# A change to a kernel

A Trainium2 kernel in raw Bass. Each change is traced through the code before it is run; then its result is given, and at the end why.

## The inputs

From the reference program:

~~~python
D_MODEL = 1024
BATCH = 1
SEQ = 256
DEPTH = 2
D_FF = 3 * D_MODEL
FFN_CONV = 3
N_BRANCH = 3
LRU_WIDTH = D_MODEL // 2
LRU_BLOCKS = 8
LRU_BLOCK_DIM = LRU_WIDTH // LRU_BLOCKS
LRU_CONV = 4
LRU_C = 8.0
DIFF_HEADS = 4
DIFF_HEAD_DIM = D_MODEL // 16
DIFF_WIDTH = DIFF_HEADS * 2 * DIFF_HEAD_DIM
ROT_DIM = DIFF_HEAD_DIM // 4
ROPE_THETA = 500000.0
Q_BLOCK = 128
RWKV_HEAD_DIM = 64
RWKV_WIDTH = D_MODEL // 2
RWKV_HEADS = RWKV_WIDTH // RWKV_HEAD_DIM
DECAY_LORA = 64
AAA_LORA = 64
GATE_LORA = 128
MV_LORA = 32
RWKV_COLS = 3 * RWKV_WIDTH + DECAY_LORA + AAA_LORA + GATE_LORA
NORM_EPS = 1e-6
SUBLN_EPS = 1e-5
GN_EPS = 64e-5
O_LX = N_BRANCH * D_MODEL
O_LY = O_LX + LRU_WIDTH
O_Q = O_LY + LRU_WIDTH
O_K = O_Q + DIFF_WIDTH
O_V = O_K + DIFF_WIDTH
O_RW = O_V + DIFF_WIDTH
IN_COLS = O_RW + RWKV_COLS
kernel_name = "hybrid_rglru_diffattn_rwkv7_adaln_block"
~~~

The reference program's inputs, by name, type and shape:

~~~text
x: float32 [1, 256, 1024]
c: float32 [1, 1024]
positions: int32 [1, 256]
w_mod: float32 [2, 1024, 6144]
b_mod: float32 [2, 6144]
norm1_g: float32 [2, 1024]
norm2_g: float32 [2, 1024]
final_g: float32 [1024]
w_in: float32 [2, 1024, 7424]
w_merge_a: float32 [2, 512, 1024]
w_merge_b: float32 [2, 512, 1024]
w_merge_c: float32 [2, 512, 1024]
w_out: float32 [2, 1024, 1024]
lru_conv_w: float32 [2, 4, 512]
lru_conv_b: float32 [2, 512]
lru_wa: float32 [2, 8, 64, 64]
lru_ba: float32 [2, 8, 64]
lru_wx: float32 [2, 8, 64, 64]
lru_bx: float32 [2, 8, 64]
lru_lambda: float32 [2, 512]
diff_lq1: float32 [2, 64]
diff_lk1: float32 [2, 64]
diff_lq2: float32 [2, 64]
diff_lk2: float32 [2, 64]
diff_subln_g: float32 [2, 128]
rwkv_mu: float32 [2, 1792]
rwkv_w0: float32 [2, 512]
rwkv_w2: float32 [2, 64, 512]
rwkv_a0: float32 [2, 512]
rwkv_a2: float32 [2, 64, 512]
rwkv_g2: float32 [2, 128, 512]
rwkv_kk: float32 [2, 512]
rwkv_ka: float32 [2, 512]
rwkv_rk: float32 [2, 8, 64]
rwkv_lnx_g: float32 [2, 512]
rwkv_lnx_b: float32 [2, 512]
rwkv_v0: float32 [1, 512]
rwkv_v1: float32 [1, 1024, 32]
rwkv_v2: float32 [1, 32, 512]
rwkv_vmu: float32 [1, 32]
ffn_up: float32 [2, 1024, 6144]
ffn_conv_w: float32 [2, 3, 6144]
ffn_conv_b: float32 [2, 6144]
ffn_down: float32 [2, 3072, 1024]
~~~

## The kernel

This version passes the check below. Parts that the changes do not touch are left out, as marked.

~~~python
import math
from contextlib import ExitStack
import numpy as np
import concourse.bass as bass
from concourse import mybir
ALU = mybir.AluOpType
ACT = mybir.ActivationFunctionType
F32 = mybir.dt.float32
F32R = mybir.dt.float32r
I32 = mybir.dt.int32
AX_X = mybir.AxisListType.X
P = 128
D = 1024
S = 256
L = 2
KT = D // P
W = 512
WT = W // P
FT = 3 * D // P
CH = 64
NCH = S // CH
RW, LR, AT, GA, MG, OU, UP, DN, PAIRS = 0, 7, 11, 17, 29, 35, 39, 63, 75
MLP = PAIRS - UP
FIRST = 16
# ... lines 25 to 29 left out
COL, NP = {}, 0
for _n, _w in _NAMES:
    COL[_n] = NP
    NP += _w
(IDENT, BLOCKS, M_LOW, M_UP, M_UPI, M_L1, M_U1, M_U2, M_U4, M_U8, M_U16, M_U32, ROT) = range(13)
# ... lines 35 to 39 left out
WL, WG, WA, WX = 0, 512, 1024, 1536
# ... lines 41 to 62 left out
EMPTIED = _emptied()
# ... lines 64 to 72 left out
        for kind in ("m", "x", "xt"):
# ... lines 74 to 83 left out
def trunk_kernel(nc, wmain, wmod, small, v1v2, params, consts, lqk, x_t, positions, y_t):
    ctx = ExitStack()
    with ctx:
        def sb(name, shape, dt=F32):
            return ctx.enter_context(nc.sbuf_tensor(name, shape, dt))
        def sem(name):
            return ctx.enter_context(nc.semaphore(name))
# ... lines 91 to 93 left out
        mring = sb("mring", [P, 2, D])
        macc = sb("macc", [P, D])
        C = sb("C", [P, NC_])
        PR = sb("PR", [P, L, NP])
        PH = sb("PH", [P, L, 20])
        SW = sb("SW", [P, 2048])
# ... lines 100 to 104 left out
        R = sb("R", [P, 24, S])
# ... lines 106 to 117 left out
        TK = sb("TK", [P, 16, S])
# ... lines 119 to 125 left out
        mod = sb("mod", [P, 12, KT])
        Acol = sb("Acol", [P, KT])
        ones = sb("ones", [P, P])
        sm = sb("sm", [P, 80])
        CSIL, NLAM, N8, SUBG, ONE1 = 0, 8, 10, 18, 20
# ... lines 131 to 133 left out
        ps = ctx.enter_context(nc.psum_tensor("ps", [P, 8, 512], F32))
# ... lines 135 to 138 left out
        ZX, XC, LRA, LRI = TK[:, 0:4, :], TK[:, 4:8, :], TK[:, 8:12, :], TK[:, 12:16, :]
        QK, VR = R[:, 0:8, :], R[:, 8:12, :]
        VF = R[:, 0:4, :]
        AVT = R[:, 12:16, :].rearrange("p a b -> p (a b)").rearrange("p (t w) -> p t w", t=2)
# ... lines 143 to 161 left out
        def mat(i):
            return C[:, i * P:(i + 1) * P]
        def col(l, name, i=0, n=1):
            return PR[:, l, COL[name] + i:COL[name] + i + n]
# ... lines 166 to 173 left out
        def duo(b):
            return ps[:, b, :].rearrange("p (t s) -> p t s", t=2)
        s_w = [sem(f"pair_landed{i}") for i in range(SLOTS)]
        s_m = [sem(f"mod_block_landed{i}") for i in range(2)]
# ... lines 178 to 182 left out
        bank_free = [sem(f"bank_free{i}") for i in range(4)]
        pre_act, pre_dve = sem("preamble_act"), sem("preamble_dve")
        bd_zero = sem("block_diagonals_zeroed")
        mod_used, mod_mm, mod_ready = sem("mod_block_used"), sem("mod_summed"), sem("mod_ready")
        x_sq, x_ss, x_rt = sem("x_squared"), sem("x_summed"), sem("x_rooted")
        h_pre, h_ready = sem("h_scaled"), sem("h_ready")
        step = sem("dve_step")
        astep = sem("act_step")
        zr_up = sem("rwkv_raw_ready")
        lora_z, lora_t, lora_mm, lora_act = sem("lora_shifted"), sem("lora_activated"), sem("lora_products"), sem("lora_read")
        zv_up, zv_ready, vf_moved, v_ready = sem("value_lora_up"), sem("value_lora_shifted"), sem("v_first_moved"), sem("v_ready")
        kk_raw, kk_sq, kk_mm, kk_rt = sem("kk_raw"), sem("kk_squared"), sem("kk_summed"), sem("kk_rooted")
        kk_used = sem("kk_root_used")
        rk_ready, bon_mm, bon_ready = sem("bonus_terms"), sem("bonus_summed"), sem("bonus_ready")
        cc_ready, cm_ready, exps = sem("log_decay_ready"), sem("log_decay_before_ready"), sem("decay_exps")
        feat = sem("rwkv_operands_ready")
        lr_up, xc_ready, lr_mm, lr_act = sem("lru_inputs_ready"), sem("lru_conv_ready"), sem("lru_gates_summed"), sem("lru_gates_ready")
        la_ready, la_act, lq_ready, lq_rt = sem("lru_log_a"), sem("lru_exps"), sem("lru_var"), sem("lru_root")
        ya_ready = sem("ya_ready")
        at_up, rot_mm, rope_mul, qk_ready = sem("qkv_ready"), sem("rotated"), sem("rotated_read"), sem("qk_ready")
        avt_mm, avt_ev = sem("v_turned"), sem("v_by_position")
# ... lines 204 to 209 left out
        t_mm, t_ev, t_init, w1_mm, w1_ev = (sem("solve_products"), sem("solve_read"), sem("solve_begun"),
# ... lines 211 to 215 left out
        gn_mm, gn_c, gn_sq, gn_rt, yc_ready = (sem("norm_summed"), sem("centred"), sem("centred_squared"),
# ... lines 217 to 224 left out
        n_step, n_astep = [0], [0]
        def tick(n):
            n[0] += 1
            return 1
        block = ctx.enter_context(nc.Block())
        @block.sync
        def _(sp):
# ... lines 232 to 275 left out
        def _(pool):
            pool.memset(SW[:, WA:WA + 2 * W], 0.0).then_inc(bd_zero, 1)
            pool.memset(sm[:, ONE1:ONE1 + 1], 1.0).then_inc(bd_zero, 1)
# ... lines 279 to 282 left out
            def mod_blocks(a, b):
                for n in range(a, b):
                    if n >= FIRST + 2:
# ... lines 286 to 296 stand in the diff
                        if tt:
                            pool.wait_ge(t_mm, base + step_no("n", par, 0) + 1)
                        pool.tensor_tensor(Tm[:, par], Nm[:, par], over(mat(M_L1), 4), ALU.mult).then_inc(t_init, 1)
                        pool.wait_ge(t_init, 6 * (2 * l + tt) + 3 * par + 1)
                        pool.tensor_tensor(Tm[:, par], Tm[:, par], over(mat(IDENT), 4), ALU.add).then_inc(t_init, 1)
# ... lines 302 to 316 stand in the diff
                    g = PAIRS * l + MG + 2 + n // 2
                    b = banks_of(g)[n % 2]
                    pool.wait_ge(bank_free[b], EMPTIED[g][b] + 1)
                    if n >= 4:
                        pool.wait_ge(mg_ready, 8 * l + n - 3)
# ... lines 322 to 330 stand in the diff
            act.wait_ge(s_pr, 16)
            act.wait_ge(bd_zero, 6)
            A(sm[:, CSIL:CSIL + 8], PR[:, 0, COL["cc"]:COL["cc"] + 8], ACT.Tanh, scale=0.5).then_inc(pre_act, 1)
            def squares(n):
                for m in range(KT):
                    if n:
                        g = PAIRS * ((n - 1) // 2) + (OU if n % 2 else PAIRS - 4) + m // 2
                        act.wait_ge(bank_free[g % 4], EMPTIED[g][g % 4] + 1)
# ... lines 339 to 361 left out
            for l in range(L):
# ... lines 363 to 381 left out
                base = 10 * l
# ... lines 383 to 420 left out
                for k in range(AT, AT + 6):
                    if l and k == AT:
                        act.wait_ge(v_ready, 2)
# ... lines 424 to 438 stand in the diff
                    while gates_out[0] < done:
                        k = GA + gates_out[0]
                        g = PAIRS * l + k
# ... lines 442 to 444 left out
                        A(G[:, 2 * (k - GA):2 * (k - GA) + 2, :], duo(g % 4), ACT.Tanh, scale=0.5).then_inc(bank_free[g % 4], 1)
# ... lines 446 to 560 left out
        def _(dve):
            V = nc.vector
            def after():
                dve.wait_ge(step, n_step[0])
# ... lines 565 to 572 left out
            def derived():
# ... lines 574 to 605 left out
                for n in range(L):
# ... lines 607 to 612 left out
                    V.tensor_scalar(sm[:, SUBG + n:SUBG + n + 1], col(n, "sub"), 1.0 - lambda_init(n), None, ALU.mult).then_inc(step, tick(n_step))
# ... lines 614 to 618 left out
                    V.tensor_scalar(sm[:, N8 + 4 * n:N8 + 4 * n + 4], sm[:, N8 + 4 * n:N8 + 4 * n + 4], -4.0, None,
# ... lines 620 to 634 stand in the diff
                    dve.wait_ge(s_first[n // 2], 16)
                    block = first_blocks(n // 2)[:, n % 2, :]
                else:
                    dve.wait_ge(s_m[n % 2], 16 * ((n - FIRST) // 2 + 1))
                    block = mring[:, n % 2, :]
                if kt == 0:
                    if u:
                        dve.wait_ge(mod_mm, u)
                    V.tensor_scalar(macc[:, :], block, sm[:, CSIL:CSIL + 1], None, ALU.mult).then_inc(mod_used, 1)
                else:
                    dve.wait_ge(mod_used, n)
                    V.scalar_tensor_tensor(macc[:, :], block, sm[:, CSIL + kt:CSIL + kt + 1], macc[:, :],
                                           ALU.mult, ALU.add).then_inc(mod_used, 1)
            def mod_vector(u):
                dve.wait_ge(mod_mm, u + 1)
                lay = 0 if u < 6 else 1
                V.tensor_tensor(mod[:, u, :], ps[:, 7, 0:8], col(lay, "bmod", 8 * (u % 6), 8), ALU.add).then_inc(mod_ready, 1)
            def mod_unit(u):
                for kt in range(8):
                    mod_block(8 * u + kt)
                mod_vector(u)
            mod_unit(0)
# ... lines 657 to 663 stand in the diff
                if u is None:
                    A_ = gain
                else:
                    dve.wait_ge(mod_ready, u + 1)
                    V.scalar_tensor_tensor(Acol[:, :], mod[:, u, :], 1.0, gain, ALU.add, ALU.mult).then_inc(step, tick(n_step))
# ... lines 669 to 683 left out
            for l in range(L):
                norm(2 * l, col(l, "n1g", 0, 8), 0 if l == 0 else 6)
                if l == 0:
# ... lines 687 to 694 stand in the diff
                shift(G[:, 2:6, :], K_, 4, l, 2)
                after()
                for j in range(4):
# ... lines 698 to 705 stand in the diff
                after()
                for j in range(4):
                    V.tensor_tensor_scan(CUM[:, j, :], C[:, RESET:RESET + S], LD[:, j, :], 0.0, ALU.mult, ALU.add).then_inc(step, tick(n_step))
                for k in (3, 4):
# ... lines 710 to 717 stand in the diff
                V.tensor_copy(mids, cum4[:, :, CH // 2 - 1]).then_inc(step, tick(n_step))
# ... lines 719 to 724 left out
                for j in range(4):
                    V.tensor_scalar(BON[:, j, :], AB[:, j, :], -1.0, col(l, "ka", j), ALU.add, ALU.mult).then_inc(step, tick(n_step))
# ... lines 727 to 734 stand in the diff
                if l:
                    dve.wait_ge(vf_moved, 1)
                shift(G[:, 10:14, :], V_, 4, l, 10)
                after()
                for j in range(4):
                    V.scalar_tensor_tensor(BON[:, j, :], R_[:, j, :], col(l, "rk", j), K_[:, j, :], ALU.mult, ALU.mult).then_inc(rk_ready, 1)
                if l:
                    dve.wait_ge(zv_up, 2)
                    zv, zd = RT[0:32, :], Acol
                    V.tensor_tensor(YB[0:32, 2, 1:S], zv[:, 0:S - 1], zv[:, 1:S], ALU.subtract).then_inc(step, tick(n_step))
                    V.tensor_scalar(YB[0:32, 2, 0:1], zv[:, 0:1], -1.0, None, ALU.mult).then_inc(step, tick(n_step))
                    after()
                    V.scalar_tensor_tensor(YB[0:32, 2, :], YB[0:32, 2, :], PR[0:32, l, COL["vmu"]:COL["vmu"] + 1], zv,
# ... lines 748 to 751 left out
                    after()
# ... lines 753 to 761 stand in the diff
                V.reciprocal(E[:, :, :], E[:, :, :]).then_inc(step, tick(n_step))
# ... lines 763 to 770 left out
                for b in range(2):
                    V.tensor_tensor(BON[:, 2 * b:2 * b + 2, :], duo(6 + b), V_[:, 2 * b:2 * b + 2, :], ALU.mult).then_inc(bon_ready, 1)
# ... lines 773 to 776 left out
                after()
# ... lines 778 to 785 stand in the diff
                    dve.wait_ge(rot_mm, 4 * l + b + 1)
                    tmp = R[:, 16 + 2 * b:18 + 2 * b, :]
                    qk = QK[:, 2 * b:2 * b + 2, :]
                    V.tensor_tensor(tmp, duo(4 + b), over(SIN[:, :], 2), ALU.mult).then_inc(rope_mul, 1)
                    V.tensor_tensor(qk, qk, over(COS[:, :], 2), ALU.mult).then_inc(step, tick(n_step))
# ... lines 791 to 810 stand in the diff
                        if t != tt:
# ... lines 812 to 816 left out
                        else:
                            V.tensor_tensor(sc[:, c, h0:h0 + 2, :], duo(b), over(C[:, NEG0:NEG0 + 2 * P], 2), ALU.add).then_inc(sc_read, 1)
# ... lines 819 to 824 left out
                def weights(tt):
# ... lines 826 to 833 left out
                    after()
# ... lines 835 to 842 stand in the diff
                    V.tensor_scalar(LRA[:, j, :], LRA[:, j, :], 1.0, sm[:, N8 + 4 * l + j:N8 + 4 * l + j + 1], ALU.add, ALU.mult).then_inc(la_ready, 1)
                dve.wait_ge(lr_act, 8 * (l + 1))
                dve.wait_ge(xc_ready, 4 * (l + 1))
                V.scalar_tensor_tensor(XC, LRI, 1.0, XC, ALU.add, ALU.mult).then_inc(step, tick(n_step))
# ... lines 847 to 849 left out
                V.scalar_tensor_tensor(LRA, LRA, 1.0, ZX, ALU.add, ALU.mult).then_inc(lq_ready, 1)
                weights(0)
                dve.wait_ge(lq_rt, l + 1)
                V.scalar_tensor_tensor(LRI, LRA, 0.5, XC, ALU.mult, ALU.mult).then_inc(step, tick(n_step))
                after()
                for j in range(4):
                    V.tensor_tensor_scan(ZX[:, j, :], E[:, j, :], LRI[:, j, :], 0.0, ALU.mult, ALU.add).then_inc(step, tick(n_step))
                after()
                for k in (LR + 2, LR + 3):
                    g = PAIRS * l + k
                    dve.wait_ge(bank_free[g % 4], EMPTIED[g][g % 4] + 1)
# ... lines 861 to 878 stand in the diff
                            V.tensor_tensor(Mm[:, par], quad(b), over(mat(M_UP), 4), ALU.mult).then_inc(t_ev, 1)
                        elif kind == "n":
                            V.tensor_tensor(Nm[:, par], quad(b), over(mat(M_LOW), 4), ALU.mult).then_inc(t_ev, 1)
                        elif kind == "nt":
                            V.tensor_tensor(TTm[:, 2 * tt + par], quad(b), over(mat(M_U1), 4), ALU.mult).then_inc(t_ev, 1)
                        elif kind == "m":
                            V.tensor_tensor(Mm[:, par], quad(b), over(mat(LEVELS[v]), 4), ALU.mult).then_inc(t_ev, 1)
# ... lines 886 to 893 stand in the diff
                for n in range(8):
                    dst = (RKm if n % 2 == 0 else RBm)[:, n // 2]
                    dve.wait_ge(rb_mm, 8 * l + n + 1)
                    V.tensor_tensor(dst, quad(4 + n % 4), over(mat(M_UPI), 4), ALU.mult).then_inc(rb_ev, 1)
                for c in range(NCH):
                    tt, rows = c // 2, slice(64 * (c % 2), 64 * (c % 2) + 64)
                    if c:
                        dve.wait_ge(u_mm, 3 * l + c)
                        V.tensor_tensor(WY[rows, tt, :], ps[rows, 4, :], WY[rows, tt, :], ALU.add).then_inc(u_ready, 1)
# ... lines 903 to 926 left out
                for b in range(2):
                    dve.wait_ge(gn_mm, 4 * l + 1 + b)
                    o = AB[:, 2 * b:2 * b + 2, :]
                    V.scalar_tensor_tensor(o, duo(4 + b), -1.0 / 64, o, ALU.mult, ALU.add).then_inc(gn_c, 1)
# ... lines 931 to 933 left out
                for j in range(4):
                    V.tensor_scalar(AB[:, j, :], AB[:, j, :], col(l, "lng", j), col(l, "lnb", j), ALU.mult, ALU.add).then_inc(step, tick(n_step))
                after()
# ... lines 937 to 944 stand in the diff
                dve.wait_ge(mod_ready, u + 1)
                V.tensor_scalar(sm[:, FH:FH + 8], mod[:, u, :], 0.5, None, ALU.mult).then_inc(step, tick(n_step))
# ... lines 947 to 989 left out
                def hidden_low(i, q):
                    dve.wait_ge(gh_ready, i * 4 + (FT * l + q + 1))
                    V.tensor_tensor(GL[:, bass.ds(i * 4 + q, 1), :], TP[:, q % 2:q % 2 + 1, :],
                                    GH[:, bass.ds(i * 4 + q, 1), :].bitcast(F32), ALU.subtract).then_inc(g_ready, 1)
                def up_tile(i, q, first=False):
                    low(i, q + 2)
                    taps(i, q)
                    if not (first and q < 2):
# ... lines 998 to 1024 stand in the diff
                for r in range(3):
                    for q in range(4):
                        n = FT + 4 * r + q + 2
# ... lines 1028 to 1040 stand in the diff
                residuals(g1, mod[:, u, :])
            norm(4, col(0, "fg", 0, 8), None)
        @block.tensor
        def _(pe):
            MM = nc.tensor.matmul
            def mod_sum(u):
                pe.wait_ge(mod_used, 8 * (u + 1))
                if u:
                    pe.wait_ge(mod_ready, u)
                for j in range(KT):
                    i = MM(ps[:, 7, j:j + 1], macc[:, j * P:(j + 1) * P], sm[:, ONE1:ONE1 + 1], start=True, stop=True)
                i.then_inc(mod_mm, 1)
# ... lines 1053 to 1075 left out
            for l in range(L):
                ones_sum(2 * l)
                if l == 0:
                    mod_sum(0)
                    mod_sum(1)
                product(l, 0, H, wait_h=16 * l)
                for k in range(1, 4):
                    product(l, k, H)
                pe.wait_ge(s_par, 48)
# ... lines 1085 to 1091 stand in the diff
                        last = MM(duo(4 + 2 * i + j // 2)[:, j % 2, :], SW[rows, WL + j * P:WL + (j + 1) * P], YA[rows, 0, :],
                                  start=True, stop=True)
# ... lines 1094 to 1096 left out
                pe.wait_ge(lora_act, 10 * l + 4)
                for j in range(4):
# ... lines 1099 to 1107 stand in the diff
                    for i in range(KT):
                        last = MM(ps[0:32, 6, 0:S], V1[:, i, :], H[:, i, :], start=(i == 0), stop=(i == KT - 1))
# ... lines 1110 to 1115 stand in the diff
                    product(l, LR + 1, H)
                else:
                    product(l, LR, H)
                    product(l, LR + 1, H)
                pe.wait_ge(kk_sq, l + 1)
                pe.wait_ge(lora_act, 10 * l + 10)
                for b in range(2):
                    last = MM(ps[:, 4 + b, :], mat(BLOCKS), E[:, 2 * b:2 * b + 2, :], start=True, stop=True)
                last.then_inc(kk_mm, 1)
                product(l, LR + 2, H)
                product(l, LR + 3, H)
                pe.wait_ge(rk_ready, 4 * (l + 1))
# ... lines 1128 to 1165 stand in the diff
                    for _ in range(n):
                        k, r = divmod(filled[0], 16)
                        m, i = divmod(r, 8)
                        g = PAIRS * l + GA + k
# ... lines 1170 to 1176 left out
                def scores(n):
# ... lines 1178 to 1180 left out
                    for i in range(nh):
                        h = h0 + i
                        last = MM(ps[:, SCORE_BANK[n], i * nk:(i + 1) * nk], QK[rows, h, t * P:(t + 1) * P], QK[rows, 4 + h, 0:nk],
# ... lines 1184 to 1186 left out
                pe.wait_ge(qk_ready, 4 * (l + 1))
                pe.wait_ge(lr_act, 8 * (l + 1))
# ... lines 1189 to 1194 stand in the diff
                scores(4)
# ... lines 1196 to 1200 left out
                for n, (kt, qt) in enumerate(((0, 0), (0, 1), (1, 1))):
# ... lines 1202 to 1215 left out
                for n in range(2):
                    pe.wait_ge(ao_sq, 2 * l + n + 1)
                    MM(ps[:, 5 + n, :], ones[:, :], E[:, 2 * n:2 * n + 2, :], start=True, stop=True).then_inc(as_mm, 1)
                fill(6)
                pe.wait_ge(feat, 4 * (l + 1))
                for n in range(8):
# ... lines 1222 to 1231 stand in the diff
                        last = nc.tensor.transpose(ps[:, 4 + n % 4, j * P:(j + 1) * P], src[:, j, t * P:(t + 1) * P], mat(IDENT))
                    last.then_inc(tk_mm, 1)
                fill(7)
# ... lines 1235 to 1240 stand in the diff
                        if kind in ("ak", "n", "nt"):
                            if kind != "nt":
                                if tt == 0:
                                    pe.wait_ge(tk_ev, 8 * l + 8)
                                else:
# ... lines 1246 to 1251 stand in the diff
                        elif kind == "m":
                            if v == 0:
                                pe.wait_ge(t_init, 6 * (2 * l + tt) + 3 * par + 3)
                                pe.wait_ge(w1_ev, 2 * l + tt + 1)
                            else:
                                pe.wait_ge(t_ev, base + step_no("x", par, v - 1) + 1)
# ... lines 1258 to 1294 left out
                for n in range(8):
                    tt, par = n // 4, (n // 2) % 2
# ... lines 1297 to 1353 left out
                for b in range(2):
                    pe.wait_ge(o_ev, 2 * (l + 1))
                    MM(ps[:, 4 + b, :], mat(BLOCKS), AB[:, 2 * b:2 * b + 2, :], start=True, stop=True).then_inc(gn_mm, 1)
# ... lines 1357 to 1359 left out
                merge(3, YB)
# ... lines 1361 to 1369 stand in the diff
                pe.wait_ge(mg_ready, 8 * (l + 1))
# ... lines 1371 to 1373 left out
                g0 = PAIRS * l + UP
                def passes(out, n, m, k, high, low, start, stop):
                    at = slice((m * KT + k) * P, (m * KT + k + 1) * P)
# ... lines 1377 to 1379 left out
                def up(i, q, first=False):
                    g = g0 + q
                    b = g % 4
                    pe.wait_ge(bank_free[b], i + EMPTIED[g][b])
                    for m in range(2):
                        pe.wait_ge(lo_ready, i * 8 + (2 * (MLP * l + q) + m + 1))
                        for k in range(KT):
                            if first and q == 0 and m == 0:
                                pe.wait_ge(hl_ready, KT * l + k + 1)
                            last = passes(ps[:, b, m * S:(m + 1) * S], q, m, k, HH[:, k, :], HL[:, k, :], k == 0, k == KT - 1)
# ... lines 1390 to 1411 stand in the diff
                    if first:
                        emptied(g, b)
                    for m in range(2):
                        pe.wait_ge(lo_ready, i * 8 + (2 * (MLP * l + FT + q) + m + 1))
                        for k in range(KT):
                            if first and q == 0 and m == 0:
                                pe.wait_ge(g_ready, FT * l + k + 1)
                            at = k if first else bass.ds(i * 8 + k, 1)
                            last = passes(ps[:, b, m * S:(m + 1) * S], q, m, k, GH[:, at, :], GL[:, at, :],
                                          first and m == 0 and k == 0, False)
                        last.then_inc((half_done, pair_done)[m], 1)
# ... lines 1423 to 1441 stand in the diff
           diff_subln_g, rwkv_mu, rwkv_w0, rwkv_w2, rwkv_a0, rwkv_a2, rwkv_g2, rwkv_kk, rwkv_ka, rwkv_rk, rwkv_lnx_g,
# ... lines 1443 to 1454 left out
    for l in range(L):
# ... lines 1456 to 1462 left out
        up = blocks(ffn_up[l])
# ... lines 1464 to 1515 left out
~~~

## The check

Each version is built for the chip and then run in the instruction-level simulator with its race detector on. The run must end, and the outputs must be finite and agree with the reference within bounds. A version can fail by a data race, a semaphore race, a deadlock, NaN or inf, wrong values, a read of memory that it has not written, or a refusal by the build. The simulator fills memory that was never written with NaN and refuses most reads of bytes that still belong to an earlier tile.

## Change 1, to the kernel above

~~~diff
--- before.py
+++ after.py
@@ -286,11 +286,11 @@
                         pool.wait_ge(mod_used, n - 1)
                     pool.dma_start(mring[:, n % 2, :], wmod[n]).then_inc(s_m[n % 2], 16)
             for l in range(L):
-                if l == 0:
-                    mod_blocks(FIRST, 34)
+                m0 = FIRST + 48 * l
+                mod_blocks(m0 + 2 * l, m0 + 18)
                 for tt in range(2):
-                    if l == 0 and tt:
-                        mod_blocks(34, 38)
+                    if tt:
+                        mod_blocks(m0 + 18, m0 + 26)
                     base = NSTEP * (2 * l + tt)
                     for par in range(2):
                         pool.wait_ge(t_ev, base + step_no("n", par, 0) + 1)
@@ -302,15 +302,12 @@
                         pool.wait_ge(t_ev, base + step_no("nt", par, 0) + 1)
                         pool.tensor_tensor(TTm[:, 2 * tt + par], TTm[:, 2 * tt + par], over(mat(IDENT), 4),
                                            ALU.add).then_inc(t_init, 1)
-                if l == 0:
-                    mod_blocks(38, 40)
+                mod_blocks(m0 + 26, m0 + 32)
                 pool.wait_ge(zy_ev, 4 * (l + 1))
                 pool.wait_ge(yb_ready, 2 * (l + 1))
                 for c in range(3):
                     gf = sm[:, GF:GF + 12].rearrange("p (j c) -> p j c", c=3)[:, :, c]
                     pool.tensor_tensor(GM[c], along(gf, P), over(mat(BLOCKS), 4), ALU.mult).then_inc(gm_ready, 1)
-                if l == 0:
-                    mod_blocks(40, 42)
                 for n in range(8):
                     m = 2 * (n % 4)
                     br = 1 + n // 4
@@ -322,9 +319,7 @@
                     pool.tensor_tensor(H[:, m:m + 2, :], H[:, m:m + 2, :], G[:, 8 * br + m:8 * br + m + 2, :],
                                        ALU.add).then_inc(mg_ready, 1)
                 if l == 0:
-                    mod_blocks(42, 88)
-                else:
-                    mod_blocks(88, 96)
+                    mod_blocks(48, 66)
         @block.scalar
         def _(act):
             A = nc.scalar.activation
@@ -424,15 +419,15 @@
                     g = PAIRS * l + k
                     act.wait_ge(pair_done, g + 1)
                     A(R[:, 2 * (k - AT):2 * (k - AT) + 2, :], duo(g % 4), ACT.Identity).then_inc(bank_free[g % 4], 1)
-                for t in range(2):
-                    act.wait_ge(avt_mm, 2 * l + t + 1)
-                    A(AVT[:, t, :], ps[:, 4 + t, :], ACT.Copy).then_inc(avt_ev, 1)
                 act.wait_ge(feat, 4 * (l + 1))
                 for i in range(2):
                     for j in range(4):
                         act.wait_ge(lr_mm, 4 * l + 2 * i + j // 2 + 1)
                         A((LRA if i == 0 else LRI)[:, j, :], duo((4 if i == 0 else 6) + j // 2)[:, j % 2, :], ACT.Tanh, scale=0.5,
                           bias=PH[:, l, 12 + 4 * i + j:13 + 4 * i + j]).then_inc(lr_act, 1)
+                for t in range(2):
+                    act.wait_ge(avt_mm, 2 * l + t + 1)
+                    A(AVT[:, t, :], ps[:, 4 + t, :], ACT.Copy).then_inc(avt_ev, 1)
                 gates_out = [0]
                 def gates(point):
                     done = int(FILLED[point]) if point < len(FILL) else 12
@@ -620,15 +615,6 @@
                                     ALU.mult).then_inc(step, tick(n_step))
                 after()
                 dve.wait_ge(pre_act, 6)
-            def mod_loop_block(i, kt):
-                dve.wait_ge(s_m[kt % 2], i * 64 + 16 * (20 - FIRST // 2 + kt // 2 + 1))
-                if kt == 0:
-                    dve.wait_ge(mod_mm, i + 5)
-                    V.tensor_scalar(macc[:, :], mring[:, 0, :], sm[:, CSIL:CSIL + 1], None, ALU.mult).then_inc(mod_used, 1)
-                else:
-                    dve.wait_ge(mod_used, i * 8 + (40 + kt))
-                    V.scalar_tensor_tensor(macc[:, :], mring[:, kt % 2, :], sm[:, CSIL + kt:CSIL + kt + 1], macc[:, :],
-                                           ALU.mult, ALU.add).then_inc(mod_used, 1)
             def mod_block(n):
                 u, kt = divmod(n, 8)
                 if n < FIRST:
@@ -657,7 +643,7 @@
             mod_unit(1)
             beside = [FIRST]
             def mod_beside(n):
-                for _ in range(n if beside[0] < 40 else 0):
+                for _ in range(n):
                     mod_block(beside[0])
                     beside[0] += 1
             def norm(n, gain, u):
@@ -687,8 +673,7 @@
                     derived()
                 dve.wait_ge(bank_free[(PAIRS * l) % 4], EMPTIED[PAIRS * l][(PAIRS * l) % 4] + 1)
                 shift(G[:, 0:2, :], YA[:, 0:2, :], 2, l, 0, lora_z)
-                if l == 0:
-                    mod_beside(2)
+                mod_beside(2)
                 for k in (1, 2):
                     g = PAIRS * l + k
                     dve.wait_ge(bank_free[g % 4], EMPTIED[g][g % 4] + 1)
@@ -698,8 +683,7 @@
                     V.tensor_scalar(KK[:, j, :], K_[:, j, :], col(l, "kk", j), None, ALU.mult).then_inc(kk_raw, 1)
                 if l:
                     V.tensor_copy(VF, V_).then_inc(vf_moved, 1)
-                if l == 0:
-                    mod_beside(2)
+                mod_beside(2)
                 dve.wait_ge(lora_act, 10 * l + 8)
                 V.tensor_scalar(AB[:, :, :], AB[:, :, :], 0.5, 0.5, ALU.mult, ALU.add).then_inc(step, tick(n_step))
                 V.tensor_scalar(LD, LD, -0.5 * EM05, -0.5 * EM05, ALU.mult, ALU.add).then_inc(step, tick(n_step))
@@ -710,8 +694,7 @@
                     g = PAIRS * l + k
                     dve.wait_ge(bank_free[g % 4], EMPTIED[g][g % 4] + 1)
                 shift(G[:, 6:10, :], R_, 4, l, 6)
-                if l == 0:
-                    mod_beside(2)
+                mod_beside(2)
                 after()
                 cum4 = CUM.rearrange("p j (c t) -> p (j c) t", t=CH)
                 mids = sm[:, MIDS:MIDS + 16]
@@ -727,8 +710,7 @@
                 after()
                 V.scalar_tensor_tensor(K_, BON[:, :, :], 1.0, K_, ALU.add, ALU.mult).then_inc(step, tick(n_step))
                 after()
-                if l == 0:
-                    mod_beside(2)
+                mod_beside(2)
                 for k in (5, 6):
                     g = PAIRS * l + k
                     dve.wait_ge(bank_free[g % 4], EMPTIED[g][g % 4] + 1)
@@ -753,9 +735,8 @@
                     V.tensor_tensor(E[:, :, :], E[:, :, :], VF, ALU.mult).then_inc(v_ready, 1)
                     dve.wait_ge(v_ready, 1)
                     V.tensor_tensor(V_, V_, E[:, :, :], ALU.add).then_inc(v_ready, 1)
-                if l == 0:
-                    mod_vector(2)
-                    mod_beside(2)
+                mod_vector(6 * l + 2)
+                mod_beside(2)
                 dve.wait_ge(kk_rt, 2 * (l + 1))
                 V.tensor_scalar(E[:, :, :], E[:, :, :], 1e-12, None, ALU.max).then_inc(step, tick(n_step))
                 after()
@@ -778,8 +759,21 @@
                 V.tensor_tensor(AB[:, :, :], AB[:, :, :], LRI, ALU.mult).then_inc(feat, 1)
                 dve.wait_ge(exps, 4 * l + 4)
                 V.scalar_tensor_tensor(KK[:, :, :], KK[:, :, :], -1.0, LRA, ALU.mult, ALU.mult).then_inc(feat, 1)
-                if l == 0:
-                    mod_beside(2)
+                mod_beside(2)
+                for k in (LR, LR + 1):
+                    g = PAIRS * l + k
+                    dve.wait_ge(bank_free[g % 4], EMPTIED[g][g % 4] + 1)
+                for j in range(4):
+                    V.tensor_scalar(XC[:, j, :], ZX[:, j, :], col(l, "cw", 12 + j), col(l, "cb", j), ALU.mult, ALU.add).then_inc(step, tick(n_step))
+                for d in (1, 2, 3):
+                    after()
+                    for j in range(4):
+                        i = V.scalar_tensor_tensor(XC[:, j, d:S], ZX[:, j, 0:S - d], col(l, "cw", 4 * (3 - d) + j), XC[:, j, d:S],
+                                                   ALU.mult, ALU.add)
+                        if d == 3:
+                            i.then_inc(xc_ready, 1)
+                        else:
+                            i.then_inc(step, tick(n_step))
                 for b in range(4):
                     g = PAIRS * l + AT + b
                     dve.wait_ge(bank_free[g % 4], EMPTIED[g][g % 4] + 1)
@@ -791,20 +785,6 @@
                     after()
                     dve.wait_ge(rope_mul, 4 * l + b + 1)
                     V.tensor_tensor(qk, qk, tmp, ALU.add).then_inc(qk_ready, 1)
-                for k in (LR, LR + 1):
-                    g = PAIRS * l + k
-                    dve.wait_ge(bank_free[g % 4], EMPTIED[g][g % 4] + 1)
-                for j in range(4):
-                    V.tensor_scalar(XC[:, j, :], ZX[:, j, :], col(l, "cw", 12 + j), col(l, "cb", j), ALU.mult, ALU.add).then_inc(step, tick(n_step))
-                for d in (1, 2, 3):
-                    after()
-                    for j in range(4):
-                        i = V.scalar_tensor_tensor(XC[:, j, d:S], ZX[:, j, 0:S - d], col(l, "cw", 4 * (3 - d) + j), XC[:, j, d:S],
-                                                   ALU.mult, ALU.add)
-                        if d == 3:
-                            i.then_inc(xc_ready, 1)
-                        else:
-                            i.then_inc(step, tick(n_step))
                 def read_scores(tt):
                     sc = S0 if tt == 0 else S1
                     for n, (t, c, h0, nh) in enumerate(SCORES):
@@ -835,8 +815,7 @@
                     for h in range(4):
                         V.scalar_tensor_tensor(sc[:, 0, h, :], sc[:, 1, h, :], sm[:, LSUM + 4 + h:LSUM + 5 + h], sc[:, 0, h, :],
                                                ALU.mult, ALU.add).then_inc(p_ready, 1)
-                if l == 0:
-                    mod_beside(2)
+                mod_beside(2)
                 read_scores(0)
                 for j in range(4):
                     dve.wait_ge(lr_act, 8 * l + j + 1)
@@ -861,18 +840,18 @@
                 for j in range(4):
                     V.tensor_tensor(YA[:, j, :], YA[:, j, :], ZX[:, j, :], ALU.mult).then_inc(ya_ready, 1)
                 read_scores(1)
-                if l == 0:
-                    mod_beside(2)
+                mod_beside(2)
                 weights(1)
                 for n, b in enumerate((7, 4)):
                     dve.wait_ge(as_rt, 2 * l + n + 1)
                     e = E[:, 2 * n:2 * n + 2, :]
                     V.scalar_tensor_tensor(YB[:, 2 * n:2 * n + 2, :], duo(b), sm[:, SUBG + l:SUBG + l + 1], e,
                                            ALU.mult, ALU.mult).then_inc(yb_ready, 1)
-                if l == 0:
-                    mod_vector(3)
+                mod_vector(6 * l + 3)
                 for tt in range(2):
                     base = NSTEP * (2 * l + tt)
+                    if tt:
+                        mod_vector(6 * l + 4)
                     for n, (kind, par, v, b) in enumerate(STEPS):
                         dve.wait_ge(t_mm, base + n + 1)
                         if kind == "ak":
@@ -886,8 +865,8 @@
                         elif kind == "x":
                             T_ = TTm[:, 2 * tt + par]
                             V.tensor_tensor(T_, T_, quad(b), ALU.add).then_inc(t_ev, 1)
-                            if l == 0 and par == 1 and v:
-                                mod_beside(1)
+                            if par == 1 and v:
+                                mod_beside(2)
                         else:
                             T_ = Tm[:, par]
                             V.tensor_tensor(T_, T_, quad(b), ALU.add).then_inc(t_ev, 1)
@@ -937,8 +916,7 @@
                 V.tensor_tensor(AB[:, :, :], AB[:, :, :], BON[:, :, :], ALU.add).then_inc(step, tick(n_step))
                 after()
                 V.tensor_tensor(AB[:, :, :], AB[:, :, :], GG[:, :, :], ALU.mult).then_inc(yc_ready, 1)
-                if l == 0:
-                    mod_vector(4)
+                mod_vector(6 * l + 5)
                 for p in (4, 5):
                     gated(p)
                 u = 2 if l == 0 else 8
@@ -998,27 +976,11 @@
                         hidden_low(i, q - 2)
                     if not (first and q < 1):
                         product(i, q - 1)
-                if l == 0:
-                    beside = [(0, 1), (2, 3), (4,), (5,), (6,), (7,), (), ()]
-                    for q in range(8):
-                        up_tile(0, q, True)
-                        for kt in beside[q]:
-                            mod_block(40 + kt)
-                    mod_vector(5)
-                    with dve.Fori(1, 3) as i:
-                        for q in range(8):
-                            up_tile(i * 2, q)
-                            for kt in beside[q]:
-                                mod_loop_block(i, kt)
-                        dve.wait_ge(mod_mm, i + 6)
-                        V.tensor_tensor(mod[:, bass.ds(i + 5, 1), :], ps[:, 7, 0:8].unsqueeze(1),
-                                        PR[:, 1, bass.ds(i * 8 + (COL["bmod"] - 8), 8)].unsqueeze(1), ALU.add).then_inc(mod_ready, 1)
-                else:
+                for q in range(4):
+                    up_tile(0, q, True)
+                with dve.Fori(1, FT // 4) as i:
                     for q in range(4):
-                        up_tile(0, q, True)
-                    with dve.Fori(1, FT // 4) as i:
-                        for q in range(4):
-                            up_tile(i, q)
+                        up_tile(i, q)
                 hidden_low(0, FT - 2)
                 product(0, FT - 1)
                 hidden_low(0, FT - 1)
@@ -1028,13 +990,12 @@
                         if n < MLP:
                             low(0, n)
                         if l == 0:
-                            if q == 0 and r:
-                                mod_vector(7 + r)
-                            mod_block(8 * (8 + r) + 2 * q)
-                            mod_block(8 * (8 + r) + 2 * q + 1)
-                        elif r < 2:
-                            mod_block(88 + 4 * r + q)
-                mod_vector(10 if l == 0 else 11)
+                            if (r, q) == (1, 0):
+                                mod_vector(6)
+                            if r < 2:
+                                mod_beside(2)
+                if l == 0:
+                    mod_vector(7)
                 u = 5 if l == 0 else 11
                 dve.wait_ge(mod_ready, u + 1)
                 g1 = PAIRS * l + PAIRS - 4
@@ -1085,7 +1046,7 @@
                 pe.wait_ge(s_sw, 80 * (l + 1))
                 pe.wait_ge(lora_t, 3 * l + 3)
                 pe.wait_ge(x_rt, 2 * l + 1)
-                pe.wait_ge(mod_ready, 2 if l == 0 else 11)
+                pe.wait_ge(mod_ready, 6 * l + 2)
                 for i in range(2):
                     rows = slice(64 * i, 64 * i + 64)
                     for j in range(4):
@@ -1099,9 +1060,8 @@
                     last = MM(duo(4 + j // 2)[:, j % 2, :], SW[:, WG + j * P:WG + (j + 1) * P], YA[:, 1, :], start=True, stop=True)
                 last.then_inc(lora_mm, 1)
                 product(l, 6, H)
-                if l == 0:
-                    pe.wait_ge(lora_act, 8)
-                    mod_sum(2)
+                pe.wait_ge(lora_act, 10 * l + 8)
+                mod_sum(6 * l + 2)
                 if l:
                     pe.wait_ge(s_v12, 32)
                     pe.wait_ge(lora_act, 10 * l + 8)
@@ -1110,6 +1070,7 @@
                     last.then_inc(zv_up, 1)
                     product(l, LR, H)
                     pe.wait_ge(zv_ready, 1)
+                    pe.wait_ge(mod_ready, 9)
                     for j in range(4):
                         last = MM(duo(6 + j // 2)[:, j % 2, :], V2[0:32, j * P:(j + 1) * P], YB[0:32, 2, :], start=True, stop=True)
                     last.then_inc(zv_up, 1)
@@ -1128,38 +1089,37 @@
                 pe.wait_ge(lora_act, 10 * l + 8)
                 if l:
                     pe.wait_ge(zv_up, 7)
-                else:
-                    pe.wait_ge(mod_ready, 3)
+                pe.wait_ge(mod_ready, 6 * l + 3)
                 for b in range(2):
                     last = MM(ps[:, 6 + b, :], mat(BLOCKS), BON[:, 2 * b:2 * b + 2, :], start=True, stop=True)
                 last.then_inc(bon_mm, 1)
                 for k in range(AT, GA):
                     product(l, k, H)
-                pe.wait_ge(kk_rt, 2 * (l + 1))
-                pe.wait_ge(bon_ready, 2 * (l + 1))
-                for b in range(4):
-                    g = PAIRS * l + AT + b
-                    pe.wait_ge(bank_free[g % 4], EMPTIED[g][g % 4] + 1)
-                    MM(ps[:, 4 + b, :], mat(ROT), QK[:, 2 * b:2 * b + 2, :], start=True, stop=True).then_inc(rot_mm, 1)
+                    b = k - AT - 1
+                    if 0 <= b < 4:
+                        g = PAIRS * l + AT + b
+                        pe.wait_ge(bank_free[g % 4], EMPTIED[g][g % 4] + 1)
+                        if b < 2:
+                            pe.wait_ge(kk_rt, 2 * (l + 1))
+                        else:
+                            pe.wait_ge(bon_ready, 2 * (l + 1))
+                        MM(ps[:, 4 + b, :], mat(ROT), QK[:, 2 * b:2 * b + 2, :], start=True, stop=True).then_inc(rot_mm, 1)
+                for i in range(2):
+                    for h in range(2):
+                        pe.wait_ge(xc_ready, 4 * l + 2 * h + 2)
+                        pe.wait_ge(rope_mul, 4 * l + 2 * i + h + 1)
+                        for j in (2 * h, 2 * h + 1):
+                            last = MM(duo((4 if i == 0 else 6) + h)[:, j % 2, :], SW[:, WA + W * i + j * P:WA + W * i + (j + 1) * P],
+                                      XC[:, j, :], start=True, stop=True)
+                        last.then_inc(lr_mm, 1)
                 for t in range(2):
                     g = PAIRS * l + AT + 4 + t
                     pe.wait_ge(bank_free[g % 4], EMPTIED[g][g % 4] + 1)
                 for t in range(2):
-                    pe.wait_ge(rope_mul, 4 * l + t + 1)
+                    pe.wait_ge(lr_act, 8 * l + 2 * t + 2)
                     for j in range(4):
                         last = nc.tensor.transpose(ps[:, 4 + t, j * P:(j + 1) * P], VR[:, j, t * P:(t + 1) * P], mat(IDENT))
                     last.then_inc(avt_mm, 1)
-                for i in range(2):
-                    for h in range(2):
-                        pe.wait_ge(xc_ready, 4 * l + 2 * h + 2)
-                        if i == 0:
-                            pe.wait_ge(avt_ev, 2 * l + h + 1)
-                        else:
-                            pe.wait_ge(rope_mul, 4 * l + 4)
-                        for j in (2 * h, 2 * h + 1):
-                            last = MM(duo((4 if i == 0 else 6) + h)[:, j % 2, :], SW[:, WA + W * i + j * P:WA + W * i + (j + 1) * P],
-                                      XC[:, j, :], start=True, stop=True)
-                        last.then_inc(lr_mm, 1)
                 filled = [0]
                 def fill(point):
                     n = FILL[point] if point < len(FILL) else 192 - filled[0]
@@ -1189,6 +1149,7 @@
                 scores(0)
                 scores(1)
                 fill(1)
+                pe.wait_ge(avt_ev, 2 * (l + 1))
                 scores(2)
                 scores(3)
                 pe.wait_ge(sc_read, 6 * l + 1)
@@ -1222,10 +1183,10 @@
                     t = n % 2
                     src = (KK, AB, K_, V_)[n // 2]
                     pe.wait_ge(yb_ready, 2 * (l + 1))
-                    if l == 0 and n == 0:
-                        mod_sum(3)
-                    if l == 0 and n == 3:
-                        pe.wait_ge(mod_ready, 4)
+                    if n == 0:
+                        mod_sum(6 * l + 3)
+                    if n == 3:
+                        pe.wait_ge(mod_ready, 6 * l + 4)
                     if n >= 4:
                         pe.wait_ge(tk_ev, 8 * l + n - 3)
                     for j in range(4):
@@ -1235,6 +1196,9 @@
                 for tt in range(2):
                     base = NSTEP * (2 * l + tt)
                     cols = slice(tt * P, (tt + 1) * P)
+                    if tt:
+                        pe.wait_ge(t_ev, base)
+                        mod_sum(6 * l + 4)
                     for n, (kind, par, v, b) in enumerate(STEPS):
                         rows = slice(64 * par, 64 * par + 64)
                         t_ = 2 * tt + par
@@ -1246,6 +1210,8 @@
                                     pe.wait_ge(t_ev, base)
                             else:
                                 pe.wait_ge(t_ev, base + par + 1)
+                            if tt and (kind, par) == ("n", 1):
+                                pe.wait_ge(mod_ready, 6 * l + 5)
                             a, bb = {"ak": (K_, KK), "n": (KK, AB), "nt": (AB, KK)}[kind]
                             for j in range(4):
                                 last = MM(quad(b)[:, j, :], a[rows, j, cols], bb[rows, j, cols], start=True, stop=True)
@@ -1361,9 +1327,8 @@
                 pe.wait_ge(gn_sq, l + 1)
                 for b in range(2):
                     MM(ps[:, 6 + b, :], mat(BLOCKS), E[:, 2 * b:2 * b + 2, :], start=True, stop=True).then_inc(gn_mm, 1)
-                if l == 0:
-                    pe.wait_ge(gn_rt, 2 * (l + 1))
-                    mod_sum(4)
+                pe.wait_ge(gn_rt, 2 * (l + 1))
+                mod_sum(6 * l + 5)
                 pe.wait_ge(yc_ready, l + 1)
                 merge(4, AB)
                 merge(5, AB)
@@ -1390,22 +1355,9 @@
                         last.then_inc((half_done, pair_done)[m], 1)
                 for q in range(4):
                     up(0, q, True)
-                if l == 0:
-                    for q in range(4, 8):
-                        up(0, q)
-                    mod_sum(5)
-                    with pe.Fori(1, 3) as i:
-                        for q in range(8):
-                            up(i * 2, q)
-                        pe.wait_ge(mod_used, i * 8 + 48)
-                        pe.wait_ge(mod_ready, i + 5)
-                        for j in range(KT):
-                            last = MM(ps[:, 7, j:j + 1], macc[:, j * P:(j + 1) * P], sm[:, ONE1:ONE1 + 1], start=True, stop=True)
-                        last.then_inc(mod_mm, 1)
-                else:
-                    with pe.Fori(1, FT // 4) as i:
-                        for q in range(4):
-                            up(i, q)
+                with pe.Fori(1, FT // 4) as i:
+                    for q in range(4):
+                        up(i, q)
                 def down(i, q, first=False):
                     g = PAIRS * l + DN + q
                     b = g % 4
@@ -1423,19 +1375,13 @@
                 for q in range(4):
                     down(0, q, True)
                 if l == 0:
-                    mod_sum(8)
+                    mod_sum(6)
                 pe.wait_ge(g_ready, FT * (l + 1))
                 with pe.Fori(1, 3) as i:
                     for q in range(4):
                         down(i, q)
-                    if l == 0:
-                        pe.wait_ge(mod_used, i * 8 + 72)
-                        pe.wait_ge(mod_ready, i + 8)
-                        for j in range(KT):
-                            last = MM(ps[:, 7, j:j + 1], macc[:, j * P:(j + 1) * P], sm[:, ONE1:ONE1 + 1], start=True, stop=True)
-                        last.then_inc(mod_mm, 1)
-                if l == 1:
-                    mod_sum(11)
+                if l == 0:
+                    mod_sum(7)
             ones_sum(4)
 def kernel(x, c, positions, w_mod, b_mod, norm1_g, norm2_g, final_g, w_in, w_merge_a, w_merge_b, w_merge_c, w_out,
            lru_conv_w, lru_conv_b, lru_wa, lru_ba, lru_wx, lru_bx, lru_lambda, diff_lq1, diff_lk1, diff_lq2, diff_lk2,
~~~

### Trace

**Step 1. Hunks in order.**
- Pool: block loads of `wmod` become per layer, `m0 = FIRST + 48 * l`; `mring`, `s_m`, `mod_used`.
- ACT: the `AVT` copies (banks 4, 5) move behind the eight `lr_act` activations.
- DVE: `mod_loop_block` goes; `mod_beside` loses its limit of 40 and runs in both layers; `macc`, `mod_used`.
- DVE: `mod_vector(6 * l + 2 .. 5)` runs in both layers; the one for `6 * l + 2` follows the `if l:` value block. Bank 7, `mod_mm`, `mod_ready`.
- DVE: the `XC` convolution moves ahead of the rotation; steps with `par == 1 and v` take two blocks.
- DVE: the up loop loses its blocks; the down part of layer 0 takes 16, with `mod_vector(6)` and `(7)`.
- PE: `mod_ready` waits are renumbered; `mod_sum` runs per layer; a new `pe.wait_ge(mod_ready, 9)` stands before the `V2` products; rotations are interleaved with the products; the LRU gates come before the value transposes; `mod_sum(4)` and its layer 1 twin come between the two `tt` halves; the sums in the loops go.

**Step 2. Do the block counts agree?**
Two units take blocks 0 to 15. In layer 0 the four `mod_beside(2)` before `mod_vector(2)` give 16 to 23. Four more, up to `read_scores(1)`, give 24 to 31. The old text brought 32 to 40 with one block per qualifying step over both halves, so there are four per half. Two each now give 32 to 39 for `tt` 0 and 40 to 47 for `tt` 1. The down part with `r < 2` gives 48 to 63. Layer 1 repeats with 64 to 95. Each `mod_vector` stands where its unit has just become complete, and all twelve occur once.

Pool loads 16–33, 34–41, 42–47 and 48–65, then 66–81, 82–89 and 90–95. None is missing or doubled.

**Step 3. Can Pool and DVE block one another over the ring?**
Block `n` waits for `mod_used` at `n - 1`, so block `n - 2` has been consumed. Block 33 needs 32, reached before DVE's steps. Blocks 32 and 33 serve the first qualifying step of `tt` 0. Blocks 34 on are issued after Pool's short `tt` 0 work, which needs only the `n` and `nt` steps. Block 41 needs 40, the end of `tt` 0; 40 and 41 then serve the first qualifying step of `tt` 1. Block 65 needs 64, the end of the down part. Layer 1 has the same offsets. The wait orders each overwrite of `mring`, and only one transfer at a time is outstanding on each `s_m`, so the sixteen partial increments cannot mix.

**Step 4. Is `macc` protected?**
The first block of unit `u` does `dve.wait_ge(mod_mm, u)`, so the sum of `u - 1` has read it. Block 40 follows `mod_vector(4)`, block 56 follows `mod_vector(6)`, block 64 follows `mod_vector(7)`. Ordered.

**Step 5. Bank 7 in layer 0.**
`mod_sum(2)` waits `lora_act` 8, by which the first eight activations have read banks 4 to 7; the bonus products in 6 and 7 wait `mod_ready` 3. `mod_sum(4)` waits `t_ev` at `base`, all steps of `tt` 0 read; step `("n", 1)` then waits `mod_ready` 5. The banks in `STEPS` are not printed. On DVE `mod_vector(4)` stands after all of `tt` 0's increments, so PE's wait can be met. `mod_sum(5)` waits `gn_rt`.

**Step 6. Rotation, gates, transposes.**
Rotation `b` follows product `AT + 1 + b` and waits for the bank_free of pair `AT + b`, so `QK` is in R. Banks 4 and 5 wait `kk_rt`, 6 and 7 wait `bon_ready`; both come from PE work already issued. Gate bank `4 + h` waits `rope_mul` `h + 1`, bank `6 + h` waits `h + 3`: the right rotation each time. Transpose `t` into bank `4 + t` waits `lr_act` `2t + 2`, both halves read. ACT's new order matches PE's. DVE makes `xc_ready` before the rotation, which needs neither gates nor transposes. `scores(2)` waits `avt_ev`. No cycle here.

**Step 7. The down part of layer 0.**
PE's `mod_sum(6)` follows four down pairs and needs `mod_used` 56, which DVE reaches at the end of `r` = 0. `mod_vector(6)` opens `r` = 1. `mod_sum(7)` needs 64, the end of `r` = 1. So before layer 1 `mod_ready` is exactly 8, and layer 1's `pe.wait_ge(mod_ready, 6 * l + 2)` passes at 8.

**Step 8. Layer 1, the value block: who raises `mod_ready` to 9?**
PE in order: `mod_sum(8)` (needs `mod_used` 72), the `V1` product into bank 6, `product(l, LR, H)`, `pe.wait_ge(zv_ready, 1)`, `pe.wait_ge(mod_ready, 9)`, then the `V2` products into banks 6 and 7. The ninth increment is `mod_vector(8)`.

DVE in order: four `mod_beside(2)` giving `mod_used` 72, so `mod_sum(8)` runs. Then `if l:` waits `zv_up` 2, computes `YB[0:32, 2, :]`, and later does `V.tensor_tensor(E[:, :, :], E[:, :, :], VF, ALU.mult)` and adds into `V_`. Only after this block comes `mod_vector(6 * l + 2)`, which is `mod_vector(8)`.

The question is whether DVE can reach `mod_vector(8)` while the `V2` products are held.

**Step 9. Does the value block need the `V2` products?**
`E` multiplying `VF`, added to `V_`, is the value gate, and it is made from the second LoRA product, `V2` times `YB`. The printed `pe.wait_ge(zv_up, 7)` before the bonus overwrites banks 6 and 7 fits this: one increment from `V1`, one from its reader, one from `V2`, four from readers of its four parts. The DVE wait itself lies in lines 748 to 751, left out. A correct `E` needs such a wait, since the previous version passed with these lines and no other printed wait orders ACT's gate before the multiplication.

So DVE waits for the gate, the gate waits for `V2`, `V2` waits for `mod_ready` 9, and that waits for DVE to leave the block. PE's queue is held at the wait, and DVE issues in order, so nothing can slip past. Before the change, `mod_vector(8)` lay in layer 0's down loop and the cycle did not exist.

**Step 10. Weighing.**
Layer 0 shows no printed fault, so the run should get to layer 1. There the cycle PE–DVE is met on every schedule. The hidden DVE wait and ACT's readers of the `V2` products are the unprinted links, and the data flow demands them. The remaining doubts, such as banks in `STEPS`, are merely possible. The forecast is a hang in layer 1 at the value LoRA.

Verdict before the run: it deadlocks (chance of passing: 4 in 100).

### Result

The version deadlocked.

~~~text
DeadlockException: Deadlock detected!
simulate(): machine quiescent with 31 timeline(s) still parked — deadlock:
  core 0 I-1312: parked on SemWait { wait: SyncWait { sync_type: semaphore, id: 143, ant_name: Some("value_lora_up"), wait_mode: sem_ge_imm, wait_value: Some(3), wait_reg: None }, receive_overhead_ns: 8 }
  core 0 I-242: parked on SemWait { wait: SyncWait { sync_type: semaphore, id: 120, ant_name: Some("pair_done"), wait_mode: sem_ge_imm, wait_value: Some(84), wait_reg: None }, receive_overhead_ns: 0 }
  core 0 I-3137: parked on SemWait { wait: SyncWait { sync_type: semaphore, id: 143, ant_name: Some("value_lora_up"), wait_mode: sem_ge_imm, wait_value: Some(7), wait_reg: None }, receive_overhead_ns: 7 }
[cut]
~~~

## Trying a fix

Steps 8 and 9 found this: the new `pe.wait_ge(mod_ready, 9)` holds the `V2` products, while `mod_vector(8)` follows the block that needs them. The waits on `value_lora_up` for 3 and 7, and on `pair_done` for 84, pair 83 (`LR + 1`), fit. The message is cut. The repair here raises `mod_ready` to 9 before that block.

~~~diff
--- before.py
+++ after.py
@@ -721,4 +721,5 @@
                 for j in range(4):
                     V.scalar_tensor_tensor(BON[:, j, :], R_[:, j, :], col(l, "rk", j), K_[:, j, :], ALU.mult, ALU.mult).then_inc(rk_ready, 1)
+                mod_vector(6 * l + 2)
                 if l:
                     dve.wait_ge(zv_up, 2)
@@ -736,5 +737,4 @@
                     dve.wait_ge(v_ready, 1)
                     V.tensor_tensor(V_, V_, E[:, :, :], ALU.add).then_inc(v_ready, 1)
-                mod_vector(6 * l + 2)
                 mod_beside(2)
                 dve.wait_ge(kk_rt, 2 * (l + 1))
~~~

At the new place `mod_used` is already 72, and `mod_sum(8)` needs only that, `mod_ready` 8 and `lora_act` 18, none of which depends on `V2`. So `mod_vector(8)` can run and PE goes on; bank 7 keeps its guard. Counts are unchanged, and layer 0 keeps its order. The rest of layer 1 has not run yet, and the banks in `STEPS` and the left-out waits may hide another fault. Chance of passing: 77 in 100.

The patched version passed the check.

The pass confirms that the cycle of step 9 is gone and that no second fault stood behind it in the simulator; the patched version was not run on a chip. The patch cures the fault and gives up no part of the change. DVE now meets its wait for `mod_sum(6 * l + 2)` before the value block. After `dve.wait_ge(zv_up, 2)`, with layer 0 kept apart, would also serve.

## Why change 1 failed

Each of these engines issues its own queue in order, so a held wait needs an increment that no work behind the wait must precede. Before the change `mod_vector(8)` lay in layer 0's down part, as `mod_vector(7 + r)` with `r` = 1, and PE had no `mod_ready` wait between the `V1` and the `V2` products; its wait for 11 earlier in layer 1 was met by layer 0's vectors. A chip would hang as well: the Trainium skill's page on debugging hangs names unsatisfiable semaphore waits as a cause.

The trace in hindsight. The forecast was right, and steps 8 and 9 decided it. Recounting gives `mod_ready` 8 at the start of layer 1 and 72 blocks used for `mod_sum(8)`. Step 9 inferred DVE's wait from left-out lines and said so; the parked waits fit it. Step 2's four blocks per half was an inference too, since the old limit `beside[0] < 40` could have capped the count and `STEPS` is not printed. The patched version keeps these counts, the order of step 6 and the bank order of step 5, and its pass settles those doubts for the simulator.

To carry over. When a change adds a wait on one engine's queue, find the instruction that raises the awaited value and check that neither it nor anything before it on its own queue needs, directly or through another engine, the work held behind the wait.
